# A change to a kernel

A Trainium2 kernel in raw Bass. Each change is traced through the code before it is run; then its result is given, and at the end why.

## The inputs

From the reference program:

~~~python
D_MODEL = 1024
BATCH = 1
SEQ = 512
DEPTH = 1
NSA_HEADS = 16
NSA_KV_GROUPS = 4
NSA_Q_PER_GROUP = NSA_HEADS // NSA_KV_GROUPS
NSA_HEAD_DIM = 64
CMP_BLOCK = 32
CMP_STRIDE = 16
CMP_HIDDEN = 4 * NSA_HEAD_DIM
SEL_BLOCK = 64
SEL_TOPK = 8
WINDOW = 512
Q_BLOCK = 64
SSM_D_INNER = 2 * D_MODEL
SSM_HEAD_DIM = 64
SSM_HEADS = SSM_D_INNER // SSM_HEAD_DIM
SSM_GROUPS = 4
SSM_STATE = 128
SSM_CONV = 4
SSM_CHUNK = 128
FFN_HIDDEN = 2816
FFN_CONV = 3
Q_W = NSA_HEADS * NSA_HEAD_DIM
KV_W = NSA_KV_GROUPS * NSA_HEAD_DIM
NSA_GATE_W = 3 * NSA_HEADS
SSM_BC_W = SSM_GROUPS * SSM_STATE
SSM_XBC_W = SSM_D_INNER + 2 * SSM_BC_W
IN_SIZES = (Q_W, KV_W, KV_W, KV_W, KV_W, KV_W, KV_W, NSA_GATE_W, SSM_D_INNER, SSM_XBC_W, SSM_HEADS, D_MODEL, D_MODEL)
IN_W = Q_W + 6 * KV_W + NSA_GATE_W + SSM_D_INNER + SSM_XBC_W + SSM_HEADS + 2 * D_MODEL
EPS = 1e-6
NEG_INF = -1e30
kernel_name = 'hybrid_nsa_ssd_convglu_block'
~~~

The reference program's inputs, by name, type and shape:

~~~text
x: float32 [1, 512, 1024]
norm1_w: float32 [1, 1024]
w_in: float32 [1, 1024, 9808]
nsa_q_gain: float32 [1, 64]
nsa_k_gain: float32 [1, 3, 64]
cmp_pe_k: float32 [1, 32, 64]
cmp_pe_v: float32 [1, 32, 64]
cmp_wk1: float32 [1, 2048, 256]
cmp_wk2: float32 [1, 256, 64]
cmp_wv1: float32 [1, 2048, 256]
cmp_wv2: float32 [1, 256, 64]
ssm_conv_w: float32 [1, 4, 3072]
ssm_conv_b: float32 [1, 3072]
ssm_dt_bias: float32 [1, 32]
ssm_a_log: float32 [1, 32]
ssm_d: float32 [1, 32]
ssm_norm_w: float32 [1, 2048]
w_proj_a: float32 [1, 1024, 1024]
w_proj_b: float32 [1, 2048, 1024]
w_out: float32 [1, 1024, 1024]
norm2_w: float32 [1, 1024]
ffn_w_up: float32 [1, 1024, 5632]
ffn_conv_w: float32 [1, 3, 5632]
ffn_conv_b: float32 [1, 5632]
ffn_w_down: float32 [1, 2816, 1024]
~~~

## The kernel

This version passes the check below. Parts that the changes do not touch are left out, as marked.

~~~python
from contextlib import ExitStack
import concourse.bass as bass
from concourse import mybir
F32 = mybir.dt.float32
F32R = mybir.dt.float32r
I32 = mybir.dt.int32
ALU = mybir.AluOpType
ACT = mybir.ActivationFunctionType
AX = mybir.AxisListType
ds = bass.ds
P = 128
T = 512
# ... lines 13 to 15 left out
G = 4
R = 4
DH = 64
# ... lines 19 to 21 left out
SH = 32
SE = SH // G
# ... lines 24 to 33 left out
CW, CB_, QG, KG = 0, 96, 120, 121
# ... lines 35 to 47 left out
OB, OC, OQ, OZ, OX = 0, 1, 2, 6, 10
# ... lines 49 to 53 left out
    before = [v for v in range(u) if slot_of(v) == slot_of(u)]
# ... lines 55 to 57 left out
class Count:
    def __init__(self, eng, sem):
        self.eng, self.sem, self.k = eng, sem, 0
    def done(self, ins):
        ins.then_inc(self.sem, 1)
        self.k += 1
    def fence(self):
        self.eng.wait_ge(self.sem, self.k)
def program(nc, io, out, spill):
    with ExitStack() as ctx:
        def sb(name, shape, dt=F32, c=ctx):
            return c.enter_context(nc.sbuf_tensor(name, shape, dt))
        def bank(name):
            return ctx.enter_context(nc.psum_tensor(name, [P, 512], F32))
        def sem(name):
            return ctx.enter_context(nc.semaphore(name))
# ... lines 74 to 78 left out
        ident = sb("ident", [P, P])
# ... lines 80 to 89 left out
        ph1 = ExitStack()
# ... lines 91 to 94 left out
        gt = sb("strict_gt", [P, P], c=ph1)
        ones = sb("ones", [P, P], c=ph1)
        negdist = sb("negdist", [P, T], c=ph1)
        negdist_c = sb("negdist_c", [P, NT, NC], c=ph1)
        anyvis = sb("anyvis", [P, NT], c=ph1)
        slopes = sb("slopes", [P, NH], c=ph1)
        gates = sb("gates", [P, NT, 48], c=ph1)
        dt_all = sb("dt_all", [P, NT, SH], c=ph1)
# ... lines 103 to 110 stand in the diff
        sq = sb("sq", [P, 2, NT, P], c=ph1)
        junk = sb("junk", [P, T], c=ph1)
        sq_k = junk[:, :].rearrange("p (b i d) -> p b i d", b=2, i=NT)
        ss = sb("ss", [P, 4, 8], c=ph1)
        rstd_qk = sb("rstd_qk", [P, 32], c=ph1)
        bcraw = sb("bcraw", [P, 2, T], c=ph1)
# ... lines 117 to 120 left out
        spt = [sb(f"spt{i}", [P, NT, SH], c=pre) for i in range(6)]
# ... lines 122 to 125 left out
        cw2 = [sb(f"cw2_{i}", [P, 2, DH], c=pre) for i in range(2)]
        hid = sb("hid", [P, 4, P], c=pre)
        hidt = sb("hidt", [NW, 2, 256], c=pre)
        kv_c = sb("kv_c", [NC, 2, G, DH], c=pre)
        sq_c = sb("sq_c", [NC, G, DH], c=pre)
        kdup = sb("kdup", [NC, G, 2, DH], c=pre)
        pre.close()
        xcx = sb("xcx", [P, 4, T], c=ph1)
        kcg = sb("kcg", [P, 2, 32], F32R, ph1)
        vcg = sb("vcg", [P, R, 2, DH], F32R, ph1)
        vst = sb("vst", [P, 2, NT, 2, DH], F32R, ph1)
# ... lines 137 to 148 left out
        zs = sb("zs", [P, NT, T], c=ph1)
# ... lines 150 to 153 left out
        piece_e = sb("piece_e", [P, 9 * T], c=ph1)
# ... lines 155 to 158 left out
        amask = [cols_e(i).rearrange("p (h n) -> p h n", h=4) for i in range(2)]
# ... lines 160 to 164 left out
        xdt = piece_a[:, 0:NT * T].rearrange("p (c t) -> p c t", c=NT)
        yoff = piece_a[:, NT * T:NT * T + T]
# ... lines 167 to 192 left out
        tb = [bank("t0"), bank("t1")]
        s0, s1, s2, ob = bank("s0"), bank("s1"), bank("s2"), bank("ob")
        w_loaded = [sem("w_loaded0"), sem("w_loaded1")]
        w_hi, w_lo, mm_done, g_rel = sem("w_hi"), sem("w_lo"), sem("mm_done"), sem("g_rel")
        x_loaded = [sem(f"x_loaded{i}") for i in range(NT)]
        p_loaded, c_loaded, cst_ready, pe_added = (sem(n) for n in ("p_loaded", "c_loaded", "cst_ready", "pe_added"))
        const_ready, prow_zero = sem("const_ready"), sem("prow_zero")
        t_fill, t_rel = sem("t_fill"), sem("t_rel")
        act_seq, dve_seq, pool_seq = sem("act_seq"), sem("dve_seq"), sem("pool_seq")
        x_rstd, sumsq, xn_ready, h_full, h_lo = (sem(n) for n in (
            "x_rstd", "sumsq", "xn_ready", "h_full", "h_lo"))
        sp_in, sp_exp, sp_u, sp_ln, ea_log, adt_ready = (sem(n) for n in (
            "sp_in", "sp_exp", "sp_u", "sp_ln", "ea_log", "adt_ready"))
        hid_ready, kc_ready, gates_ready = (sem(n) for n in ("hid_ready", "kc_ready", "gates_ready"))
        r_hi, r_lo, kcs_hi = sem("r_hi"), sem("r_lo"), sem("kcs_hi")
# ... lines 208 to 214 stand in the diff
        y_ready, z_ready = sem("y_ready"), sem("z_ready")
        o_stored, z_stored = [sem("o_stored0"), sem("o_stored1")], sem("z_stored")
        conv_done, xc_ready = sem("conv_done"), sem("xc_ready")
        am_ready, seg_fill, seg_exp, m_ready, ymm = (sem(n) for n in (
            "am_ready", "seg_fill", "seg_exp", "m_ready", "ymm"))
        xdt_ready, state_ready, yz_ready, ysq_done, yn_rstd, yn_ready = (sem(n) for n in (
            "xdt_ready", "state_ready", "yz_ready", "ysq_done", "yn_rstd", "yn_ready"))
        bar = [sem("phase1_over"), sem("phase2_over"), sem("pre_over")]
        y_loaded = [sem(f"y_loaded{i}") for i in range(6)]
        yT_hi, yT_lo, xr_loaded = sem("yT_hi_done"), sem("yT_lo_done"), sem("xr_loaded")
        mrg_ready, m_hi, m_lo = sem("mrg_ready"), sem("m_hi"), sem("m_lo")
        x1T_fill, h2_hi, h2_lo, rrow_fill, rrow_ready = (sem(n) for n in (
            "x1T_fill", "h2_hi", "h2_lo", "rrow_fill", "rrow_ready"))
        x1_ready, x1_sumsq, x1_rstd, o_ready = (sem(n) for n in ("x1_ready", "x1_sumsq", "x1_rstd", "o_ready"))
        x1_acc, o_acc, out_done = sem("x1_acc"), sem("o_acc"), [sem(f"out_done{i}") for i in range(NT)]
        silu_u, u_conv, a_ready, a_hi, a_lo = (sem(n) for n in (
# ... lines 231 to 233 left out
        K_BACK, K_Y, K_CMP, K_XZ, K_BT, K_ST, K_YO = 0, 4, 16, 42, 46, 48, 51
# ... lines 235 to 245 left out
        def conv_tile(q):
            return xcx[:, q, :] if q < 4 else xbc[:, q - 4, :]
# ... lines 248 to 258 left out
        def w_in_cols(c, n=P):
            return io["w_in"][0, :, c:c + n] if isinstance(c, int) else io["w_in"][0, :, ds(c, n)]
        @block.sync
        def _(sp):
# ... lines 263 to 281 left out
            rows = [(0, CW, cw.rearrange("w (b p) -> (w b) p", p=P), 96),
# ... lines 283 to 297 left out
            for q, name in enumerate(("ssm_dt_bias", "ssm_a_log")):
                sp.dma_start(drow[:, q, :], io[name].broadcast_to((P, SH))).then_inc(p_loaded, 16)
            sp.dma_start(drow[:, 2, :], io["ssm_d"].broadcast_to((P, SH))).then_inc(c_loaded, 16)
# ... lines 301 to 380 left out
            for q in range(FB):
                wide_load(U_DN + q, io["ffn_w_down"][0], q % (FB // 2), q // (FB // 2))
                if q >= FB - 5 and q < FB - 1:
                    store(q - (FB - 5))
            for n in range(NT, 2 * NT):
# ... lines 386 to 391 stand in the diff
            for tile in (ident[:, :],):
                seq.done(nc.gpsimd.memset(tile, 0.0))
            for tile in (tri_le[:, :], gt[:, :], anyvis[:, :]):
                seq.done(nc.gpsimd.memset(tile, 1.0))
            seq.done(nc.gpsimd.iota(negdist[:, :], [[1, T]], base=P - T, channel_multiplier=-1,
# ... lines 397 to 399 left out
            seq.fence()
            nc.gpsimd.affine_select(out=ident[:, :], in_=ident[:, :], compare_op=ALU.not_equal, fill=1.0, base=0,
                                    pattern=[[-1, P]], channel_multiplier=1).then_inc(const_ready, 1)
            nc.gpsimd.affine_select(out=tri_le[:, :], in_=tri_le[:, :], compare_op=ALU.is_ge, fill=0.0, base=0,
                                    pattern=[[1, P]], channel_multiplier=-1).then_inc(const_ready, 1)
            nc.gpsimd.affine_select(out=gt[:, :], in_=gt[:, :], compare_op=ALU.is_gt, fill=0.0, base=0,
                                    pattern=[[-1, P]], channel_multiplier=1).then_inc(const_ready, 1)
            nc.gpsimd.memset(ones[:, :], 1.0).then_inc(const_ready, 1)
            nc.gpsimd.affine_select(out=negdist[:, :], in_=negdist[:, :], compare_op=ALU.is_ge, fill=NEG, base=T - P,
                                    pattern=[[-1, T]], channel_multiplier=1).then_inc(const_ready, 1)
            nc.gpsimd.affine_select(out=negdist_c[:, :, :], in_=negdist_c[:, :, :], compare_op=ALU.is_ge, fill=NEG,
# ... lines 411 to 417 stand in the diff
                if not isinstance(tau, int) or tau >= 2:
                    pe.wait_ge(t_rel, tau - 1)
            def transposes(tau, par, pieces):
                fill(tau)
                for dst, src in pieces:
                    n = src.shape[0]
                    last = nc.tensor.transpose(dst, src, ident[0:n, 0:n])
                last.then_inc(t_fill, 1)
# ... lines 426 to 443 left out
            def half_pair(u, h, between=None):
# ... lines 445 to 448 left out
                for t in range(2):
                    cols = slice(P * (2 * h + t), P * (2 * h + t + 1))
# ... lines 451 to 478 left out
            pe.wait_ge(const_ready, CONSTS)
# ... lines 480 to 497 left out
            ins.then_inc(t_fill, 1)
            block_of(7)
            def hid_back():
# ... lines 501 to 506 left out
                ins.then_inc(t_fill, 1)
            def second():
# ... lines 509 to 516 left out
                ins.then_inc(t_fill, 1)
            half_pair(8, 0, {0: hid_back, 4: second})
            half_pair(9, 1)
            pe.wait_ge(adt_ready, 1)
# ... lines 521 to 524 left out
            ins.then_inc(t_fill, 1)
# ... lines 526 to 532 left out
            ins.then_inc(t_fill, 1)
            block_of(12)
            pe.drain().then_inc(bar[2], 1)
            for g in range(G):
                def T_(k):
                    tau = tau_of(g, k)
                    return tau, tau % 2
# ... lines 540 to 545 left out
                def comp_scores(tiles):
# ... lines 547 to 554 left out
                    if NT - 1 in tiles:
                        ins.then_inc(c_fill, 1)
# ... lines 557 to 568 left out
                def weighted_values(n):
                    r, br = n // 2, n % 2
                    if n == 0:
                        pe.wait_ge(v_lo, g * 2 + 2)
                        pe.wait_ge(c_rel, g + 1)
# ... lines 574 to 634 left out
                def xz_transposes(c):
                    pe.wait_ge(xc_ready, g * 2 + 1)
                    tau, par = T_(K_XZ + c)
                    transposes(tau, par, [(tb[par][:, P * b:P * (b + 1)], xcx[:, b, P * c:P * (c + 1)])
# ... lines 639 to 641 left out
                def seg(k):
                    pe.wait_ge(am_ready, g * 8 + (k + 1))
                    if k >= 2:
                        pe.wait_ge(seg_exp, g * 8 + (k - 1))
                    for h in range(4):
                        ins = nc.tensor.matmul((s1, s2)[k % 2][:, P * h:P * (h + 1)], amask[k % 2][:, h, :],
                                               tri_le[:, :], start=True, stop=True)
                    ins.then_inc(seg_fill, 1)
                pe.wait_ge(xc_ready, g * 2 + 2)
                for q in range(2):
                    tau, par = T_(K_BT + q)
# ... lines 653 to 660 left out
                def states(c):
                    tau, par = T_(K_ST + c)
                    pe.wait_ge(t_rel, tau_of(g, K_BT + 1) + 1)
                    pe.wait_ge(xdt_ready, g * 4 + (c + 2))
                    fill(tau)
                    nc.tensor.matmul(tb[par][:, :], Bt[:, c, :], xdt2[:, c, :], start=True, stop=True).then_inc(t_fill, 1)
                block_of(u0 + OX + 1, {2: lambda: states(0), 4: lambda: states(1), 6: lambda: states(2)})
                def step(k):
# ... lines 669 to 688 stand in the diff
                    if k % 2 == 1 and k < 7:
                        cc = c + 1
                        tau, par = T_(K_YO + c)
                        pe.wait_ge(state_ready, g * 3 + cc)
                        fill(tau)
                        nc.tensor.matmul(tb[par][:, :], xbc[:, 1, P * cc:P * (cc + 1)], state[:, cc - 1, :],
                                         start=True, stop=True).then_inc(t_fill, 1)
# ... lines 696 to 717 left out
            def wide_unit(u, rows, k0, banks, first, last, acc):
                pe.wait_ge(w_lo, u + 1)
                w, wl = wide(whi[slot_of(u)]), wide(wlo[slot_of(u)])
                for i in range(NT):
                    for kk in range(2):
                        hi, lo = (t[:, k0 + kk, P * i:P * (i + 1)] for t in rows)
# ... lines 724 to 780 left out
        def _(act):
            seq = Count(act, act_seq)
            def hi(u):
# ... lines 784 to 786 left out
                nc.scalar.activation(whi[slot_of(u)][:, :, :], wraw[u % 2][:, :, :], ACT.Copy).then_inc(w_hi, 1)
            def t_wait(tau):
                act.wait_ge(t_fill, tau + 1)
            def split_h(src_tau, wcol, dst):
                for k in range(KD):
# ... lines 792 to 795 left out
                    nc.scalar.activation(hstage[k % 2][:, :], tb[tau % 2][:, :], ACT.Copy,
                                         scale=pcol[:, 2, wcol + k:wcol + k + 1]).then_inc(h_full, 1)
                    nc.scalar.activation(dst[0][:, k, :], tb[tau % 2][:, :], ACT.Copy,
                                         scale=pcol[:, 2, wcol + k:wcol + k + 1]).then_inc(t_rel, 1)
# ... lines 800 to 810 left out
            for i in (2, 3):
                nc.scalar.activation(xt[:, i, :], xt[:, i, :], ACT.Copy, scale=rstd[:, i:i + 1]).then_inc(xn_ready, 1)
            t_wait(0)
            nc.scalar.activation(pcol[:, :, :], tb[0][:, 0:384].rearrange("p (q n) -> p q n", q=3), ACT.Copy).then_inc(t_rel, 1)
# ... lines 815 to 817 left out
            nc.scalar.activation(spt[5][:, 0, :], drow[:, 1, :], ACT.Exp).then_inc(ea_log, 1)
# ... lines 819 to 821 left out
            nc.scalar.activation(small[:, :], gb[0][:, :], ACT.Copy).then_inc(g_rel, 1)
            def stack_tokens(b):
# ... lines 824 to 826 left out
                for half in range(2):
                    rows_ = src[DH * half:DH * (half + 1), :]
                    gg = 2 * blk + half
                    nc.scalar.activation(cst[q][0:DH, gg, :], rows_[:, 0:T:2], ACT.Copy).then_inc(cst_ready, 1)
# ... lines 831 to 834 left out
            def evac_x(g, q):
# ... lines 836 to 839 left out
                nc.scalar.activation(raw_tile(q), gb[u % 2][:, :], ACT.Copy).then_inc(g_rel, 1)
                hi(u + 3)
            def first_tap(g, q):
                col = conv_col(g, q)
                act.wait_ge(g_rel, x_unit(g, q) + 1)
                nc.scalar.activation(conv_tile(q), raw_tile(q), ACT.Identity, scale=pcol[:, 0, col + 72 + CW:col + 73 + CW],
                                     bias=pcol[:, 0, col + CB_:col + CB_ + 1]).then_inc(tap_done, 1)
# ... lines 847 to 862 left out
            nc.scalar.activation(spt[0][:, :, :], tb[1][:, :].rearrange("p (i n) -> p i n", i=NT)[:, :, 48:80],
                                 ACT.Copy).then_inc(t_rel, 1)
# ... lines 865 to 880 left out
            nc.scalar.activation(hid[:, :, 0:NW], tb[1][:, :].rearrange("p (q n) -> p q n", q=4)[:, :, 0:NW],
                                 ACT.Copy).then_inc(t_rel, 1)
            t_wait(12)
            nc.scalar.activation(kv_c[:, :, :, :].rearrange("p q g d -> p (q g d)"), tb[0][0:NC, :], ACT.Copy).then_inc(t_rel, 1)
# ... lines 885 to 891 left out
            nc.scalar.activation(kcT[:, :, 0:NC], tb[0][:, 0:P].rearrange("p (g c) -> p g c", g=G)[:, :, 0:NC], ACT.Copy,
                                 scale=pcol[:, 0, KG:KG + 1]).then_inc(t_rel, 1)
            act.wait_ge(t_rel, TP)
            nc.scalar.activation(kcs[:, 0, :, :], kcT[:, :, :], ACT.Copy).then_inc(kcs_hi, 1)
# ... lines 896 to 901 left out
            def comp_bias(g):
                for r in range(R):
                    nc.scalar.activation(cbias[:, :, r, :], negdist_c[:, :, :], ACT.Copy,
                                         scale=slopes[:, g * R + r:g * R + r + 1]).then_inc(cb_ready, 1)
            def spill_to(kt, src, stored):
                act.dma_start(spill[ds(kt, 1)].rearrange("a p t -> p (a t)"), src).then_inc(stored, 16)
            def y_square(g, c):
                act.wait_ge(yz_ready, g * 4 + (c + 1))
                if c:
                    act.wait_ge(ysq_done, g * 4 + c)
                nc.scalar.activation(junk[:, :], zs[:, c, :], ACT.Square, accum_out=stat[:, c:c + 1]).then_inc(ysq_done, 1)
            def y_scale(g):
                act.wait_ge(yn_rstd, g + 1)
                for c in range(2):
                    nc.scalar.activation(zs[:, c, :], zs[:, c, :], ACT.Copy, scale=rstd[:, c:c + 1]).then_inc(yn_ready, 1)
            def y_back_out(g):
                act.wait_ge(t_rel, tau_of(g + 1, K_Y))
                for b in range(4):
                    tau = tau_of(g + 1, K_Y + b)
                    t_wait(tau)
                    nc.scalar.activation(ystage[:, b, :], tb[tau % 2][:, :], ACT.Copy,
                                         scale=pcol[:, 2, ds(g * 4 + (SN + b), 1)]).then_inc(y_ready, 1)
                    act.wait_ge(y_ready, g * 4 + (b + 1))
                    act.sem_inc(t_rel, 1)
                    spill_to(g * 4 + (8 + b), ystage[:, b, :], z_stored)
            def head_bias(g, r):
                nc.scalar.activation(hbias[r % 2][:, :], negdist[:, :], ACT.Copy,
                                     scale=slopes[:, g * R + r:g * R + r + 1]).then_inc(hb_ready, 1)
            def value_high(br):
                nc.scalar.activation(vst[:, br, :, 0, :], tokq[:, 2 + br, :, DH:P], ACT.Copy).then_inc(v_hi, 1)
# ... lines 932 to 935 left out
            for g in range(G):
                u0 = U_GRP + GROUP_BLOCKS * g
                def T_(k):
                    tau = tau_of(g, k)
                    return tau, tau % 2
                def evac_gate(u, dst):
                    act.wait_ge(mm_done, u + 1)
                    nc.scalar.activation(dst, gb[u % 2][:, :], ACT.Copy).then_inc(g_rel, 1)
                    hi(u + 3)
                def evac_z(n):
                    u, h, half = u0 + OQ + n, n % 2, n // 2 - 2
                    act.wait_ge(mm_done, u + 1)
                    nc.scalar.activation(zs[:, 2 * h:2 * h + 2, 256 * half:256 * (half + 1)],
                                         gb[u % 2][:, :].rearrange("p (i n) -> p i n", i=2), ACT.Copy).then_inc(g_rel, 1)
# ... lines 950 to 965 left out
                def heads_high(e):
# ... lines 967 to 969 left out
                    if e in (1, 2):
                        nc.scalar.activation(khh[e - 1][:, :], tb[par][:, :], ACT.Copy,
                                             scale=pcol[:, 0, gain:gain + 1]).then_inc(r_hi, 1)
                    else:
                        r = 0 if e == 0 else 2
                        for rows in (slice(0, DH), slice(DH, P)):
                            nc.scalar.activation(qs[r + rows.start // DH][rows, :], tb[par][rows, :], ACT.Copy,
                                                 scale=pcol[rows, 0, gain:gain + 1]).then_inc(r_hi, 1)
# ... lines 978 to 986 left out
                def out_half(r):
# ... lines 988 to 991 left out
                    nc.scalar.activation(obuf[r // 2][to:to + DH, :], ob[fr:fr + DH, :], ACT.Copy).then_inc(o_half, 1)
# ... lines 993 to 995 left out
                def exps(n, tiles=(3, 2, 1, 0)):
                    for i in tiles:
                        act.wait_ge(s_rel, g * SG + (3 * n + {3: 0, 2: 1, 1: 2, 0: 2}[i] + 1))
                        o, w = off[i], P * (i + 1)
                        nc.scalar.activation(prob[n % 2][:, o:o + w], sneg[n % 2][:, o:o + w], ACT.Exp, scale=-1.0,
# ... lines 1001 to 1010 left out
                for n in range(8):
# ... lines 1012 to 1017 left out
                    for j in range(NT):
                        tau, par = T_(K_UNIT[n] + j)
# ... lines 1020 to 1023 left out
                        nc.scalar.activation(pT[0][:, offT[j]:offT[j] + w], tb[par][:, 0:w], ACT.Copy).then_inc(pT_hi, 1)
                        if 0 < n < 7 and j == 1:
                            exps(n + 1, (3, 2))
                    if n == 1:
                        for q in range(2):
                            tau, par = T_(K_CMP + q)
                            t_wait(tau)
                            nc.scalar.activation(pcT[0][:, 256 * q:256 * (q + 1)], tb[par][:, 0:256], ACT.Copy).then_inc(pcT_hi, 1)
# ... lines 1032 to 1034 left out
                        exps(n + 1, (1, 0))
                    if n < 6:
                        first_tap(g, CONVS[n])
                    if n == 7:
                        act.wait_ge(conv_done, g * 6 + 6)
                        nc.scalar.activation(xcx[:, :, :], xcx[:, :, :], ACT.Silu).then_inc(xc_ready, 1)
# ... lines 1041 to 1050 stand in the diff
                nc.scalar.activation(zs[:, :, :], zs[:, :, :], ACT.Silu).then_inc(z_ready, 1)
                evac_late(0)
                o_out(1)
                act.wait_ge(t_rel, tau_of(g, K_BT))
                for q in range(2):
                    tau, par = T_(K_BT + q)
                    t_wait(tau)
                    nc.scalar.activation(Bt[:, 2 * q:2 * q + 2, :].rearrange("p c n -> p (c n)"), tb[par][:, 0:256],
                                         ACT.Copy).then_inc(t_rel, 1)
                def seg_e(k):
                    act.wait_ge(seg_fill, g * 8 + (k + 1))
# ... lines 1062 to 1068 left out
                for c in range(3):
                    tau, par = T_(K_ST + c)
                    t_wait(tau)
                    dst = state[:, 0, :] if c == 0 else stc[:, c - 1, :]
                    nc.scalar.activation(dst, tb[par][:, :], ACT.Copy).then_inc(t_rel, 1)
# ... lines 1074 to 1096 left out
            for s in range(EARLY_GATES + 1, GATE_BLOCKS):
# ... lines 1098 to 1101 left out
                if s < EARLY_GATES + 7:
                    i = s - EARLY_GATES - 1
                    act.wait_ge(y_loaded[i], 16)
                    nc.scalar.activation(yT[0][:, 4 * i:4 * i + 4, :], yT[1][:, 4 * i:4 * i + 4, :].bitcast(F32),
                                         ACT.Copy).then_inc(yT_hi, 1)
            for m2 in range(KD // 2):
                for j in range(2):
# ... lines 1109 to 1112 left out
                    nc.scalar.activation(pj[:, 0, :], gb[B_MRG % 2][:, :], ACT.Copy).then_inc(g_rel, 1)
# ... lines 1114 to 1116 left out
                    nc.scalar.activation(pj[:, 1, :], gb[(B_MRG + 1) % 2][:, :], ACT.Copy).then_inc(g_rel, 1)
                    hi(u + 5)
                    act.wait_ge(mrg_ready, m * 2 + 4)
                    nc.scalar.activation(mT[0][:, ds(m, 1), :].rearrange("p a t -> p (a t)"), hstage[j][:, :],
                                         ACT.Copy).then_inc(m_hi, 1)
# ... lines 1122 to 1130 left out
            def h2_high(k):
                act.wait_ge(x1T_fill, k + 1)
                nc.scalar.activation(h2T[0][:, k, :], x1T_banks[k % 4][:, :], ACT.Copy,
                                     scale=pcol[:, 2, N2 + k:N2 + k + 1]).then_inc(h2_hi, 1)
# ... lines 1135 to 1154 left out
            nc.scalar.activation(rrow[:, :], tb[0][:, :], ACT.Copy).then_inc(rrow_ready, 1)
# ... lines 1156 to 1158 left out
            def a_round(j):
                act.wait_ge(a_ready, j + 1)
                dst = aT[0][:, j, :] if isinstance(j, int) else aT[0][:, ds(j, 1), :].rearrange("p a t -> p (a t)")
                nc.scalar.activation(dst, u_a[:, :], ACT.Copy).then_inc(a_hi, 1)
# ... lines 1163 to 1172 left out
        def _(dve):
# ... lines 1174 to 1230 left out
            def conv(g, q):
# ... lines 1232 to 1234 left out
                dve.wait_ge(tap_done, 6 * g + q + 1)
# ... lines 1236 to 1250 left out
            for q in range(2):
# ... lines 1252 to 1255 left out
                for dst, half in ((cst2[q], 1), (cst[q], 0)):
# ... lines 1257 to 1259 left out
                    V.tensor_tensor(dst[:, :, :].rearrange("p g (w k) -> p (g w) k", k=8),
                                    cst[q][:, :, :].rearrange("p g (w k) -> p (g w) k", k=8),
                                    pcol[:, 1, c0:c0 + 8].unsqueeze(1).broadcast_to((P, G * T // 16, 8)),
                                    ALU.add).then_inc(pe_added, 1)
            dve.wait_ge(sp_exp, 1)
            V.tensor_scalar(u[:, :, :], e[:, :, :], 1.0, None, ALU.add).then_inc(sp_u, 1)
            lo(7)
            dve.wait_ge(sp_u, 1)
            seq.done(V.scalar_tensor_tensor(w[:, :, :], u[:, :, :], -1.0, e[:, :, :], ALU.add, ALU.subtract))
            seq.done(V.reciprocal(dt_all[:, :, :], u[:, :, :]))
            seq.fence()
            seq.done(V.scalar_tensor_tensor(w[:, :, :], w[:, :, :], -1.0, dt_all[:, :, :], ALU.mult, ALU.mult))
            dve.wait_ge(sp_ln, 1)
            seq.fence()
            seq.done(V.tensor_tensor(w[:, :, :], w[:, :, :], lnu[:, :, :], ALU.add))
            seq.fence()
            seq.done(V.scalar_tensor_tensor(dt_all[:, :, :], raw[:, :, :], 0.0, w[:, :, :], ALU.max, ALU.add))
            seq.fence()
            V.scalar_tensor_tensor(adt[:, :, :], dt_all[:, :, :], -1.0,
                                   al[:, 0, :].unsqueeze(1).broadcast_to((P, NT, SH)), ALU.mult, ALU.mult).then_inc(adt_ready, 1)
# ... lines 1280 to 1284 left out
            seq.fence()
            seq.done(V.tensor_tensor(vc_all[:, :, 1, :], kv_c[:, 1, :, :], vc_all[:, :, 0, :].bitcast(F32), ALU.subtract))
            seq.done(V.tensor_reduce(stat[0:NC, :], sq_c[:, :, :], AX.X, ALU.add))
            seq.fence()
            rsqrt(rstd[0:NC, 0:G], stat[0:NC, :], G, 1.0 / DH)
            for a in range(2):
                ins = V.tensor_tensor(kdup[:, :, a, :], kv_c[:, 0, :, :],
                                      rstd[0:NC, 0:G].unsqueeze(2).broadcast_to((NC, G, DH)), ALU.mult)
# ... lines 1293 to 1302 left out
            seq.fence()
            qk_root()
            lo(13)
            dve.wait_ge(kcs_hi, 1)
            seq.done(V.tensor_tensor(kcs[:, 1, :, :], kcT[:, :, :], kcs[:, 0, :, :].bitcast(F32), ALU.subtract))
            dve.sem_inc(r_lo, 2)
            dve.drain().then_inc(bar[2], 1)
# ... lines 1310 to 1318 stand in the diff
            def key_consts(g):
                V.tensor_copy(kcg[:, :, :], kcs[:, :, g:g + 1, :].rearrange("p h a c -> p h (a c)")).then_inc(gcopy_ready, 1)
            def value_consts(g):
                for r in range(R):
                    ins_ = V.tensor_copy(vcg[32 * r:32 * r + NC, r, :, :], vc_all[:, g, :, :].bitcast(F32))
                    if r < R - 1:
# ... lines 1325 to 1328 left out
            def q_norm(e, b):
                rs = rstd_qk[:, 8 * b:8 * b + 8]
                V.tensor_tensor(tokn[e][:, :, :].rearrange("p i (a d) -> p (i a) d", a=2),
                                tokq[:, b, :, :].rearrange("p i (a d) -> p (i a) d", a=2),
                                rs.unsqueeze(2).broadcast_to((P, 2 * NT, DH)), ALU.mult).then_inc(tokn_ready, 1)
            def k_norm(e, b):
                rs = rstd_qk[:, 8 * b:8 * b + 8].rearrange("p (i a) -> p i a", i=NT)[:, :, 0:1]
                V.tensor_tensor(tokn[e][:, :, :].rearrange("p i (a d) -> p i a d", a=2),
                                tokq[:, b, :, 0:DH].unsqueeze(2).broadcast_to((P, NT, 2, DH)),
                                rs.unsqueeze(2).broadcast_to((P, NT, 2, DH)), ALU.mult).then_inc(tokn_ready, 1)
            def y_root(gy):
# ... lines 1340 to 1342 left out
                for c in (2, 3):
                    V.tensor_scalar(zs[:, c, :], zs[:, c, :], rstd[:, c:c + 1], None, ALU.mult).then_inc(yn_ready, 1)
            def value_low(g, br):
                dve.wait_ge(v_hi, g * 2 + (br + 1))
                V.tensor_tensor(vst[:, br, :, 1, :], tokq[:, 2 + br, :, DH:P], vst[:, br, :, 0, :].bitcast(F32),
# ... lines 1348 to 1354 left out
            for g in range(G):
                u0 = U_GRP + GROUP_BLOCKS * g
                def T_(k):
                    return tau_of(g, k)
                def rel(k):
                    dve.wait_ge(t_rel, T_(k) + 1)
                gcols = gates[:, :, ds(g * 12, 12)].rearrange("p i (r b) -> p i r b", b=3)
                cs3 = cs[:, :, :, :].rearrange("p i r c -> p (i r) c")[:, :, 0:NC]
                def q_lo(e, r):
                    dve.wait_ge(r_hi, g * 6 + (2 if e == 0 else 6))
                    bank_ = tb[T_(K_BACK + e) % 2]
                    for rows, other in ((slice(0, DH), slice(DH, P)), (slice(DH, P), slice(0, DH))):
                        t_ = qs[r + rows.start // DH]
                        V.scalar_tensor_tensor(t_[other, :], bank_[rows, :], pcol[rows, 0, QG:QG + 1],
                                               t_[rows, :].bitcast(F32), ALU.mult, ALU.subtract).then_inc(r_lo, 1)
# ... lines 1370 to 1398 left out
                dve.wait_ge(c_fill, g + 1)
                dve.wait_ge(cb_ready, g * R + R)
                V.tensor_tensor(cs3, ob[:, :].rearrange("p (n c) -> p n c", c=32)[:, :, 0:NC],
                                cbias[:, :, :, :].rearrange("p i r c -> p (i r) c"), ALU.add).then_inc(c_rel, 1)
                dve.wait_ge(c_rel, g + 1)
                seq.done(V.tensor_reduce(cstat[:, 0, :], cs3, AX.X, ALU.max))
                seq.fence()
                V.tensor_tensor(cs3, cs3, cstat[:, 0, :].unsqueeze(2).broadcast_to((P, NT * R, NC)),
                                ALU.subtract).then_inc(c_sub, 1)
                lo(u0 + 3)
                def comp_probs():
                    dve.wait_ge(c_exp, g + 1)
                    seq.done(V.tensor_reduce(cstat[:, 0, :], cs3, AX.X, ALU.add))
                    seq.fence()
                    seq.done(V.reciprocal(cstat[:, 1, :], cstat[:, 0, :]))
                    seq.fence()
                    seq.done(V.tensor_tensor(cstat[:, 2, :].rearrange("p (i r) -> p i r", i=NT),
                                             cstat[:, 1, :].rearrange("p (i r) -> p i r", i=NT),
                                             anyvis[:, :].unsqueeze(2).broadcast_to((P, NT, R)), ALU.mult))
                    seq.fence()
                    seq.done(V.tensor_tensor(cstat[:, 0, :].rearrange("p (i r) -> p i r", i=NT),
                                             cstat[:, 2, :].rearrange("p (i r) -> p i r", i=NT), gcols[:, :, :, 0], ALU.mult))
                    seq.fence()
                    V.tensor_tensor(cs3, cs3, cstat[:, 0, :].unsqueeze(2).broadcast_to((P, NT * R, NC)),
                                    ALU.mult).then_inc(pc_ready, 1)
                def scale(n):
# ... lines 1425 to 1427 left out
                    seq.fence()
                    seq.done(V.tensor_tensor(pscale[n % 2][:, :], pscale[n % 2][:, :], gcols[:, :, r, 1 + br], ALU.mult))
                    seq.fence()
# ... lines 1431 to 1436 left out
                def p_low(n):
                    if n == 0 and g:
                        rel(K_UNIT[0] - 1)
                    for j in range(NT):
                        dve.wait_ge(pT_hi, g * 32 + (4 * n + j + 1))
                        w = P * (NT - j)
                        V.tensor_tensor(pT[1][:, offT[j]:offT[j] + w], tb[T_(K_UNIT[n] + j) % 2][:, 0:w],
                                        pT[0][:, offT[j]:offT[j] + w].bitcast(F32), ALU.subtract).then_inc(t_rel, 1)
                def cmp_low():
                    for q in range(2):
                        dve.wait_ge(pcT_hi, g * 2 + (q + 1))
                        cols = slice(256 * q, 256 * (q + 1))
                        V.tensor_tensor(pcT[1][:, cols], tb[T_(K_CMP + q) % 2][:, 0:256], pcT[0][:, cols].bitcast(F32),
                                        ALU.subtract).then_inc(t_rel, 1)
                def out_fold(r):
                    dve.wait_ge(o_half, g * R + (r + 1))
                    half = slice(DH * (r % 2), DH * (r % 2) + DH)
# ... lines 1454 to 1467 stand in the diff
                        ttr(n + 1)
                    if n in (2, 4, 6):
                        out_fold(n // 2 - 1)
                    if n == 7 and g < G - 1:
                        seq.fence()
# ... lines 1473 to 1483 left out
                    if n == 0:
                        comp_probs()
                        if g:
                            value_consts(g)
                    if n == 1:
# ... lines 1489 to 1499 stand in the diff
                dve.sem_inc(xdt_ready, 1)
                for c in range(3):
                    V.tensor_tensor(heads(xdt2[:, c, :]), heads(xdt[:, c, :]),
                                    bc(dec[:, 1, c, ds(g * SE, SE)]), ALU.mult).then_inc(xdt_ready, 1)
                dve.wait_ge(s_fill, g * SG + SG)
# ... lines 1505 to 1520 stand in the diff
                        dve.wait_ge(yz_ready, g * 4 + c)
# ... lines 1522 to 1534 stand in the diff
                            V.tensor_copy(rstd[:, 0:1], state[:, 0, 0:1]).then_inc(state_ready, 1)
                        else:
                            seq.done(V.tensor_tensor(heads(state[:, k, :]), heads(state[:, k - 1, :]),
                                                     bc(dec[:, 2, k, ds(g * SE, SE)]), ALU.mult))
                            seq.fence()
                            V.tensor_tensor(state[:, k, :], state[:, k, :], stc[:, k - 1, :], ALU.add).then_inc(state_ready, 1)
# ... lines 1541 to 1572 left out
            for m2 in range(KD // 2):
                for j in range(2):
                    m = m2 * 2 + j
                    def one(t, k):
                        return t[:, ds(k, 1), :].rearrange("p a t -> p (a t)")
# ... lines 1578 to 1585 left out
                    V.tensor_tensor(hstage[j][:, :], pj[:, 0, :], pj[:, 1, :], ALU.add).then_inc(mrg_ready, 1)
# ... lines 1587 to 1597 left out
            for n in range(2 * NT):
# ... lines 1599 to 1606 left out
                V.tensor_tensor(x1[:, i, cols], tok_banks[h][i][:, :], xres[:, i, cols], ALU.add).then_inc(x1_ready, 1)
# ... lines 1608 to 1622 left out
            V.tensor_copy(rcol[:, :, :], rstd[:, 0:NT].unsqueeze(2).broadcast_to((P, NT, P))).then_inc(x1_rstd, 1)
            lo(U_UP + 2)
            dve.wait_ge(rrow_ready, 1)
            def u_taps(j, q):
# ... lines 1627 to 1638 left out
                V.scalar_tensor_tensor(u_c[q][:, 2:T], u_raw[q][:, 0:T - 2], tap(0), u_c[q][:, 2:T],
                                       ALU.mult, ALU.add).then_inc(u_conv, 1)
# ... lines 1641 to 1664 left out
            for n in range(2 * NT):
# ... lines 1666 to 1675 left out
                V.tensor_tensor(otile[i][:, :], tok_banks[h][i][:, :], x1[:, i, D // 2 * h:D // 2 * (h + 1)],
                                ALU.add).then_inc(o_ready, 1)
# ... lines 1678 to 1695 left out
~~~

## The check

Each version is built for the chip and then run in the instruction-level simulator with its race detector on. The run must end, and the outputs must be finite and agree with the reference within bounds. A version can fail by a data race, a semaphore race, a deadlock, NaN or inf, wrong values, a read of memory that it has not written, or a refusal by the build. The simulator fills memory that was never written with NaN and refuses most reads of bytes that still belong to an earlier tile.

## Change 1, to the kernel above

~~~diff
--- before.py
+++ after.py
@@ -103,8 +103,6 @@
         adt = sb("adt", [P, NT, SH], c=ph1)
         dec = sb("dec", [P, 3, NT, SH], c=ph1)
         drow = sb("drow", [P, 3, SH], c=ph1)
-        dcol = sb("dcol", [P, SH // 2], c=ph1)
-        diagD = sb("diagD", [P, 4, P], c=ph1)
         kcT = sb("kcT", [P, G, 32], c=ph1)
         kcs = sb("kcs", [P, 2, G, 32], F32R, ph1)
         vc_all = sb("vc_all", [NC, G, 2, DH], F32R, ph1)
@@ -208,7 +206,7 @@
         tokn_ready, gcopy_ready, vcg_ready = sem("tokn_ready"), sem("gcopy_ready"), sem("vcg_ready")
         v_hi, v_lo, pT_hi, pcT_hi = (sem(n) for n in ("v_hi", "v_lo", "pT_hi_done", "pcT_hi_done"))
         o_half, o_fold, hb_ready, cb_ready = sem("o_half"), sem("o_fold"), sem("hb_ready"), sem("cb_ready")
-        c_fill, c_rel, tap_done, diag_ready = sem("c_fill"), sem("c_rel"), sem("tap_done"), sem("diag_ready")
+        c_fill, c_rel, tap_done, xd_ready = sem("c_fill"), sem("c_rel"), sem("tap_done"), sem("xd_ready")
         s_fill, s_rel, c_sub, c_exp, pc_ready = (sem(n) for n in (
             "s_fill", "s_rel", "c_sub", "c_exp", "pc_ready"))
         p_exp, p_ready, pv_done = sem("p_exp"), sem("p_ready"), sem("pv_done")
@@ -386,6 +384,7 @@
                 store(n)
             for i in range(NT):
                 sp.wait_ge(out_done[i], 32)
+        CONSTS = 7
         @block.gpsimd
         def _(pool):
             seq = Count(pool, pool_seq)
@@ -411,7 +410,17 @@
                                     base=-31, pattern=[[P, NT], [-16, NC]], channel_multiplier=1).then_inc(const_ready, 1)
             nc.gpsimd.affine_select(out=anyvis[:, :], in_=anyvis[:, :], compare_op=ALU.is_ge, fill=0.0,
                                     base=-31, pattern=[[P, NT]], channel_multiplier=1).then_inc(const_ready, 1)
-        CONSTS = 7
+            pool.wait_ge(adt_ready, 1)
+            pool.wait_ge(const_ready, CONSTS)
+            for g in range(G):
+                for k in range(8):
+                    if g or k >= 2:
+                        pool.wait_ge(seg_fill, g * 8 + (k - 1))
+                    if k == 0:
+                        pool.wait_ge(c_rel, g + 1)
+                    nc.gpsimd.tensor_tensor(amask[k % 2][:, :, :], gt[:, :].unsqueeze(1).broadcast_to((P, 4, P)),
+                                            adt[:, k // 2, g * SE + 4 * (k % 2):g * SE + 4 * (k % 2) + 4].unsqueeze(
+                                                2).broadcast_to((P, 4, P)), ALU.mult).then_inc(am_ready, 1)
         @block.tensor
         def _(pe):
             def fill(tau):
@@ -669,20 +678,16 @@
                     c = k // 2
                     yb = (ob, s0)[c % 2]
                     if k == 0:
-                        pe.wait_ge(diag_ready, g * 4 + 4)
                         pe.wait_ge(o_fold, g * R + R)
                     if k == 2:
                         pe.wait_ge(s_rel, g * SG + SG)
                     if k >= 4 and k % 2 == 0:
                         pe.wait_ge(yz_ready, g * 4 + (c - 1))
-                    for b in (2 * (k % 2), 2 * (k % 2) + 1):
-                        nc.tensor.matmul(yb[:, P * b:P * (b + 1)], xcx[:, b, P * c:P * (c + 1)], diagD[:, b, :],
-                                         start=k % 2 == 0 and b == 0, stop=False)
                     pe.wait_ge(m_ready, g * 8 + (k + 1))
                     for h in range(4):
                         e = 4 * (k % 2) + h
                         ins = nc.tensor.matmul(yb[:, DH * e:DH * (e + 1)], Ldec[k % 2][:, h, :],
-                                               xdt[:, c, DH * e:DH * (e + 1)], start=False, stop=k % 2 == 1 and h == 3)
+                                               xdt[:, c, DH * e:DH * (e + 1)], start=e == 0, stop=e == SE - 1)
                     ins.then_inc(ymm, 1)
                     if k < 6:
                         seg(k + 2)
@@ -1041,10 +1046,6 @@
                     evac_mid(n)
                     if n == 2 and g < G - 1:
                         comp_bias(g + 1)
-                    if n == 3:
-                        for b in range(4):
-                            nc.scalar.activation(diagD[:, b, :], ident[:, :], ACT.Copy,
-                                                 scale=dcol[:, g * 4 + b:g * 4 + b + 1]).then_inc(diag_ready, 1)
                 out_half(3)
                 nc.scalar.activation(xbc[:, :, :], xbc[:, :, :], ACT.Silu).then_inc(xc_ready, 1)
                 act.wait_ge(g_rel, u0 + OX)
@@ -1310,9 +1311,6 @@
             dve.wait_ge(bar[2], 3)
             dve.wait_ge(const_ready, CONSTS)
             dve.wait_ge(c_loaded, 80)
-            for half in range(2):
-                rows = slice(DH * half, DH * (half + 1))
-                seq.done(V.tensor_copy(dcol[rows, :], drow[rows, 2, half:SH:2]))
             seq.done(V.memset(cs[:, :, :, :], 0.0))
             seq.done(V.tensor_scalar(vcg[:, :, :, :].rearrange("p r a d -> p (r a d)"), negdist[:, :], 0.0, None, ALU.mult))
             seq.fence()
@@ -1454,14 +1452,9 @@
                     V.tensor_tensor(obuf[r // 2][half, :], ob[half, :], obuf[r // 2][half, :], ALU.add).then_inc(o_fold, 1)
                 def bc(ap, n=SE, w=DH):
                     return ap.unsqueeze(2).broadcast_to((P, n, w))
+                xd = [sq[:, c, :, :].rearrange("p i n -> p (i n)") for c in range(2)] + [xcx[:, 2, :], xcx[:, 3, :]]
                 def heads(ap):
                     return ap.rearrange("p (e d) -> p e d", e=SE)
-                def am(k):
-                    c, half = k // 2, k % 2
-                    if k >= 2:
-                        dve.wait_ge(seg_fill, g * 8 + (k - 1))
-                    V.tensor_tensor(amask[k % 2][:, :, :], gt[:, :].unsqueeze(1).broadcast_to((P, 4, P)),
-                                    bc(adt[:, c, ds(g * SE + 4 * half, 4)], 4, P), ALU.mult).then_inc(am_ready, 1)
                 for n in range(8):
                     scale(n)
                     if n < 7:
@@ -1489,11 +1482,13 @@
                         cmp_low()
                     if 0 < n < 7:
                         conv(g, CONVS[n - 1])
-                am(0)
-                am(1)
                 out_fold(3)
                 for c in range(NT):
                     dve.wait_ge(t_fill, T_(K_XZ + c) + 1)
+                    if c == 2:
+                        dve.wait_ge(t_fill, T_(K_XZ + 3) + 1)
+                    V.tensor_tensor(heads(xd[c]), heads(tb[T_(K_XZ + c) % 2][:, :]),
+                                    bc(drow[:, 2, ds(g * SE, SE)]), ALU.mult).then_inc(xd_ready, 1)
                     V.tensor_tensor(heads(xdt[:, c, :]), heads(tb[T_(K_XZ + c) % 2][:, :]), bc(dt_all[:, c, ds(g * SE, SE)]),
                                     ALU.mult).then_inc(t_rel, 1)
                 rel(K_XZ + 3)
@@ -1505,16 +1500,17 @@
                 V.tensor_tensor(CBm[:, :, :], s0[:, :].rearrange("p (c n) -> p c n", c=NT),
                                 tri_le[:, :].unsqueeze(1).broadcast_to((P, NT, P)), ALU.mult).then_inc(s_rel, 1)
                 dve.wait_ge(s_rel, g * SG + SG)
+                dve.wait_ge(xd_ready, g * 4 + 4)
                 lo(u0 + 12)
                 def combine(c):
                     dve.wait_ge(ymm, g * 8 + (2 * c + 2))
                     yb = (ob, s0)[c % 2]
                     if c == 0:
                         dve.wait_ge(z_ready, g + 1)
-                        return V.tensor_tensor(zs[:, c, :], yb[:, :], zs[:, c, :], ALU.mult).then_inc(yz_ready, 1)
-                    seq.done(V.tensor_tensor(yoff[:, :], yb[:, :], yoff[:, :], ALU.add))
+                        dve.wait_ge(xd_ready, g * 4 + 4)
+                    seq.done(V.tensor_tensor(xd[c], yb[:, :], xd[c], ALU.add))
                     seq.fence()
-                    V.tensor_tensor(zs[:, c, :], yoff[:, :], zs[:, c, :], ALU.mult).then_inc(yz_ready, 1)
+                    V.tensor_tensor(zs[:, c, :], xd[c], zs[:, c, :], ALU.mult).then_inc(yz_ready, 1)
                 def from_state(c):
                     dve.wait_ge(t_fill, T_(K_YO + c - 1) + 1)
                     if c > 1:
@@ -1522,13 +1518,13 @@
                     V.tensor_tensor(heads(yoff[:, :]), heads(tb[T_(K_YO + c - 1) % 2][:, :]),
                                     bc(dec[:, 0, c, ds(g * SE, SE)]), ALU.mult).then_inc(t_rel, 1)
                     rel(K_YO + c - 1)
+                    seq.done(V.tensor_tensor(xd[c], xd[c], yoff[:, :], ALU.add))
+                    seq.fence()
                 for k in range(8):
                     c = k // 2
                     dve.wait_ge(seg_exp, g * 8 + (k + 1))
                     V.tensor_tensor(Ldec[k % 2][:, :, :], Ldec[k % 2][:, :, :],
                                     CBm[:, c:c + 1, :].broadcast_to((P, 4, P)), ALU.mult).then_inc(m_ready, 1)
-                    if k < 6:
-                        am(k + 2)
                     if k < 3:
                         rel(K_ST + k)
                         if k == 0:
~~~

### Trace

1. The hunks in order.
 - SBUF: `dcol` [P,16] and `diagD` [P,4,P] go. Semaphore `diag_ready` is replaced by `xd_ready`.
 - `CONSTS = 7` moves above the gpsimd block. That block gains 32 `tensor_tensor` writes of `amask[k % 2]`, which wait on `adt_ready`, `const_ready`, `seg_fill` and `c_rel`, and increment `am_ready`.
 - PE `step`: the `diag_ready` wait and the `diagD` matmuls go. The start and stop flags on `ob`/`s0` become `e == 0` and `e == SE - 1`.
 - ACT: the `diagD` fill goes. DVE: the `dcol` copies and `am` go.
 - DVE: `xd` aliases `sq[:,0]`, `sq[:,1]`, `xcx[:,2]` and `xcx[:,3]`. It is filled from `tb` times `drow[:,2]`, then updated in `from_state` and `combine`.

2. New Pool operands. `gt`, `adt` and `amask` are float32 SBUF, so the Trainium skill's ban on GpSimd touching PSUM is not met. The output is [P,4,P]. `gt` broadcasts to that shape, and the adt slice of 4 heads broadcasts over P. For g=3, k=7 the slice is 28:32 of chunk 3, inside SH=32. `adt` is whole after `adt_ready` 1. The Pool's own constants are whole at `const_ready` 7: ident, tri_le, gt, ones, negdist, negdist_c, anyvis. The Trainium skill warns that consecutive Pool instructions are no barrier between Q7 cores. The `const_ready` wait supplies one for `gt`, and each multiply stays on its own partitions.

3. Slot reuse in `amask`. At g=0, k=0 and 1 there is no earlier segment. At k=2 the wait is `seg_fill >= 1`, which is seg(0), the last reader of slot 0. At g=0, k=7 it is 6, meaning seg(5). At g=1, k=0 it is 7, meaning seg(6), and k=1 waits 8, meaning seg(7). At g=3, k=7 it is 30, the group's seg(5). Each wait names the preceding reader of the same slot. PE waits `am_ready, g * 8 + (k + 1)`, and only Pool increments that semaphore now, in one queue. The counts match.

4. Could Pool write `amask` too early over other contents of `piece_e`? DVE formerly did this after all eight attention units. Now k=0 needs `c_rel, g + 1`. DVE raises `c_rel` after waiting `bar[2]` at 3, so buffers of the closed `pre` stack are covered in group 0. It also follows `c_fill`, so the compressed-score matmuls, and the PE work completed before them, are behind it. The other views of `piece_e` are in omitted lines, so an aliased attention buffer cannot be excluded or asserted. The chosen wait does order tenants whose last use precedes the compressed scores.

5. Did the old `am_ready` also protect PSUM? seg(0) and seg(1) overwrite `s1` and `s2`, and DVE used to raise `am_ready` after reading the scores there. The PE stream has `pe.wait_ge(xc_ready, g * 2 + 2)` after the definition of `seg`, before any call. ACT raises `xc_ready` after `exps(7)`, which waited `s_rel` up to g*SG+24. The same path waits `conv_done` 6, so the scores and convolutions are finished. That ordering survives through ACT.

6. Accumulation in `step`. For even k, e runs 0..3 and the e=0 matmul starts, clearing the bits of the whole bank in all four written quadrants. Columns 64e to 64e+63 for e=1..7 then meet clear bits and overwrite. Each column is written once, and e=7 stops at odd k. The Trainium skill's rule for groups sharing a bank (start only on the first matmul, disjoint columns) is satisfied. `ob` is free by `o_fold g*R+R`, and `s0` by `s_rel g*SG+SG`. At k=4 `ob` is reused after `yz_ready` g*4+1, which follows the fenced read of `yb` in combine(0).

7. The numbers in `xd`. `tb` after transpose c has tokens on partitions and 512 columns as e*64+d. `drow[:,2,g*8:g*8+8]` gives one D per head. The old `dcol[rows, g*4+b]` held D of head 2(g*4+b)+half, which is head g*8+2b+half, so the mapping is the same. `drow` is loaded before DVE passes `c_loaded` 80. The sum is D·x, plus `yoff` for c≥1, plus the matmul result, then times silu(z), the same terms as before.

8. Does overwriting `xcx[:,2]` spoil a transpose? Every XZ transpose reads all four b. At c=2 DVE waits `t_fill` for K_XZ+3 before writing. Does that hang? `fill(tau)` needs `t_rel >= tau-1`, so K_XZ+3 needs the release of K_XZ+1, done by DVE at c=1. K_XZ+2 is still unreleased in the other bank, which is allowed. The printed `t_fill`/`t_rel` protocol closes no cycle. Omitted lines 639–641 hold the call sites.

9. Is `xcx` needed later in the group? The diagonal matmuls were the late readers and are gone. The next group's `first_tap` on ACT rewrites `xcx`. The last read of `xd[3]` is the instruction that increments `yz_ready` to g*4+4, and ACT's `y_square(g, 3)` waits for that value. `y_back_out(g)` comes at K_Y of the next group, after the squares and their scaling, and before that group's `first_tap` calls. `y_square`'s call site is omitted, but the data flow puts it before `y_back_out(g)`.

10. Is `sq` free for `xd[0]` and `xd[1]`? Blocks OQ..OQ+3 precede the z blocks, which `evac_z` takes at n=4..7. So the next group's q and k squares appear to belong to n=0..3, with their reduction on DVE by n=7, before the XZ loop. The following write to `sq` would be in the next group, behind `y_square`. The square lines themselves are omitted.

11. Read-after-write on DVE. The fill increments `xd_ready` and DVE waits g*4+4 before any addition. `from_state` waits its own `t_rel` through `rel(K_YO + c - 1)` before reading `yoff`, then fences after the add. `combine` fences before multiplying. The next `from_state` cannot overwrite `yoff` early, since the fence completes its reader and the kept `yz_ready` wait also stands. The pass over `tb` that fills `xd` precedes the xdt op whose `t_rel` frees the bank, both on one FIFO queue.

12. Weighing: no printed line shows a fault. The riskiest accesses are the early Pool write of `amask`, held by `c_rel, g + 1` and `seg_fill`, and the reuse of `xcx`/`sq`, held by the K_XZ+3 wait and `yz_ready`. The remaining doubt is an omitted alias in `piece_e` or a late use of `sq`, which would appear as a race. The forecast is a pass.

Verdict before the run: it passes the check (chance of passing: 77 in 100).

### Result

The version passed the check.

## Why change 1 passed

A near version failed with a data race:

~~~text
RaceCondition: Single-core race (core 0)
READ(cw1_1) without proper synchronization with prior op WRITE(piece_e) which is Pool instruction #19, but this READ is only synchronized with Pool instructions through #18.
Prior Instruction I-662 :  PL TensorTensor wait:S[y_ready]>=0 out=[dt.float32@piece_e_set:[[4608, 128], [1, 512]]] in=[dt.float32@strict_gt_set:[[128, 128], [0, 4], [1, 128]], dt.float32@adt_set:[[128, 128], [1, 4], [0, 128]]] op=AluOpType.mult  update:S[am_ready]++1
[cut]
~~~

From that version to this one:

~~~diff
--- before.py
+++ after.py
@@ -418,5 +418,5 @@
                         pool.wait_ge(seg_fill, g * 8 + (k - 1))
                     if k == 0:
-                        pool.wait_ge(y_ready, 4 * g)
+                        pool.wait_ge(c_rel, g + 1)
                     nc.gpsimd.tensor_tensor(amask[k % 2][:, :, :], gt[:, :].unsqueeze(1).broadcast_to((P, 4, P)),
                                             adt[:, k // 2, g * SE + 4 * (k % 2):g * SE + 4 * (k % 2) + 4].unsqueeze(
~~~

The place most easily broken is the first Pool write of each group into `amask`, a view of `piece_e`. DVE used to write it late in its own stream, after the eight attention units; Pool now runs free and is held only by the printed waits. At g=0, k=0 no `seg_fill` wait applies, so `pool.wait_ge(c_rel, g + 1)` is the only one tied to the group. DVE raises `c_rel` to 1 after `dve.wait_ge(bar[2], 3)`, hence after the pre-phase drains, and after `c_fill`.

The near version had `pool.wait_ge(y_ready, 4 * g)` there. At g=0 that is `y_ready>=0`, as I-662 shows: no wait. Pool then wrote `piece_e` while a read of `cw1_1`, a tensor whose definition is left out, was not ordered with it; a race reported between the two means that they share bytes, and `cw1_1` is likely a pre-phase buffer. The rule, from the code and the message: a write that reuses bytes another engine accessed must wait on something that follows the former tenant's last access. For later slots, `pool.wait_ge(seg_fill, g * 8 + (k - 1))` names the previous reader of the same `amask`.

On a chip. No chip run of this version is shown, and a pass in the simulator leaves that open.

The trace in hindsight. The forecast was right. Step 4 decided it: it asked whether Pool writes `piece_e` too early and closed group 0 by `c_rel` following `bar[2]`, the very ordering the near version lacked. It left the other aliases of `piece_e` open; the pass settles those for the simulator.

Step 5 says that `exps(7)` "waited `s_rel` up to g*SG+24"; the printed formula gives 3*7+2+1 = 24, so the number stands. Steps 8, 9 and 10 rested partly on left-out lines: call sites of the transposes and of `y_square`, and the use of `sq`.

To carry over. When work moves to another engine's queue, check for its first trip that the new wait is not met at zero and that it follows the last access of whatever held those bytes before.
